# A change to a kernel

A Trainium2 kernel in Tile. Each change is traced through the code before it is run; then its result is given, and at the end why.

## The inputs

From the reference program:

~~~python
D_MODEL = 1024
BATCH = 1
SEQ = 512
DEPTH = 1
HEAD_DIM = 64
D_ATTN = D_MODEL // 2
D_RWKV = D_MODEL - D_ATTN
N_Q_HEADS = D_ATTN // HEAD_DIM
N_KV_HEADS = max(1, N_Q_HEADS // 4)
Q_PER_KV = N_Q_HEADS // N_KV_HEADS
D_KV = N_KV_HEADS * HEAD_DIM
WINDOW = 128
BLOCK = 128
N_BUCKETS = 32
MAX_DISTANCE = 128
N_RWKV_HEADS = D_RWKV // HEAD_DIM
LORA_DECAY = 64
LORA_ICLR = 64
LORA_GATE = 128
RWKV_COLS = 3 * D_RWKV + LORA_DECAY + LORA_ICLR + LORA_GATE
RWKV_SPLITS = (D_RWKV, 2 * D_RWKV, 3 * D_RWKV, 3 * D_RWKV + LORA_DECAY, 3 * D_RWKV + LORA_DECAY + LORA_ICLR)
D_IN = D_ATTN + 2 * D_KV + RWKV_COLS
D_FF = 4 * D_MODEL
CONV_WIDTH = 3
NORM_EPS = 1e-6
GN_EPS = 64e-5
NEG_INF = -1e30
DEPTH_2 = 2
ROT_DIM = HEAD_DIM // 4
ROPE_THETA = 500000.0
Q_BLOCK = 128
EPS = 1e-6
FOX_HEADS = D_MODEL // (2 * HEAD_DIM)
FOX_WIDTH = FOX_HEADS * HEAD_DIM
FOX_FGATE_BIAS = 3.0
DIFF_V_DIM = 2 * HEAD_DIM
DIFF_HEADS = D_MODEL // (2 * DIFF_V_DIM)
DSA_NOPE = HEAD_DIM - ROT_DIM
def setup_inputs(seed=0):
    out = dict(first_inputs(seed))
    for name, value in second_inputs(seed + 1).items():
        if name != "x":
            out[name + "_2"] = value
    return out
def setup_inputs(seed=0):
    import zlib
    import numpy as np
    out = dict(_drawn_inputs(seed))
    spreads = {}
    factors = {'norm_mix_post': 2.691,
     'norm_ffn_pre': 2.943,
     'norm_ffn_post': 3.988,
     'sinks': 4.297,
     'ln_x_g': 3.039,
     'attn_norm_2': 3.798,
     'ffn_norm_2': 4.288,
     'final_norm_2': 2.848,
     'ev_fgate_b_2': 5.496,
     'ev_lambda_q1_2': 3.653,
     'ev_lambda_k1_2': 2.684,
     'ev_subln_2': 7.25,
     'od_kv_norm_2': 8.0,
     'ffn_conv_b_2': 4.213}
    for name, (base, spread) in spreads.items():
        noise = np.random.default_rng([zlib.crc32(name.encode()), seed]).standard_normal(out[name].shape)
        drawn = base * np.exp(spread * noise) if base else spread * noise
        out[name] = __import__('jax').numpy.asarray(drawn.astype(out[name].dtype))
    for name, factor in factors.items():
        out[name] = (out[name] * factor).astype(out[name].dtype)
    return out
~~~

## The kernel

This version passes the check below. Parts that the changes do not touch are left out, as marked.

~~~python
import math
from contextlib import ExitStack, contextmanager
import numpy as np
import concourse.bass as bass
import concourse.tile as tile
from concourse import mybir
from concourse._compat import with_exitstack
F32 = mybir.dt.float32
F32R = mybir.dt.float32r
BF16 = mybir.dt.bfloat16
I32 = mybir.dt.int32
AF = mybir.ActivationFunctionType
OP = mybir.AluOpType
AX = mybir.AxisListType
PSUM = bass.MemoryType.PSUM
DRAM = bass.MemoryType.DRAM
CFG = {'order': 'D0 PK A0 D1 Q0 Q1 I0 A1 I1 J0 B0 Q2 S0 Q3 D2 A2 J1 I2 S1 B1 S2 J2 D3 s0 S3 A3 I3 r1 J3 s2 s1 B2 s3 B3 r0 r2 r3 F', 'inv': 'VVVV', 'rt': 'G', 'bt': 'G', 'bh': 'G', 'kh': 'G', 'kk': 'V', 't1': 'V', 'th': 'G', 'at': 'A', 'ti': 'A', 'sh': 'V', 'bb': 'bbbs', 'ob': 'onno', 'fa': 2, 'oa': 2, 'yc': [1, 1], 'xc': [1, 1], 'xa': ['GVGGGGVV', 'GVGGVGGV'], 'ev': 0, 'mb': 'qqb', 'fb': 'qqb', 'rc': 1, 'xm': [('ld', 'cs', 'th', 'dec')], 'xf': [('z', 'z', 'z', 'z')], 'mp': 'on', 'fp': 'os', 'rkv': 5, 'wo0': 0, 'wo1': 0, 'up': 0, 'wi': 0, 'spare': '', 'ahead': 'bno|a', 'hpi': 200, 'uact': 'A'}
P = 128
S = 512
D = 1024
NB = 4
HD = 64
NEG = -1e30
GONE = -3e38
KAPPA = math.exp(-0.5)
ROT = 16
INV_FREQ = np.array([1.0, 0.1939227432012558, 0.03760603070259094, 0.007292664609849453,
                     0.0014142135623842478, 0.00027424818836152554, 5.3182957344688475e-05,
                     1.0313385246263351e-05], np.float32)
TWO_PI_PARTS = (6.25, 0.033203125, -1.8e-05)
# ... lines 31 to 37 left out
GLOBAL = {"x": 8, "hh": 8, "hl": 8, "nsq": 2, "bc": 1}
BANKS = dict(q=2, b=1, n=1, a=1, o=1)
PAIRS = 1
PV = {}
def _pv_layout():
    at = 0
    for name, n in (("n_mix_pre", 8), ("n_mix_post", 8), ("n_ffn_pre", 8), ("n_ffn_post", 8), ("shift", 14),
                    ("w0", 4), ("a0", 4), ("k_k", 4), ("k_a", 4), ("r_k", 4), ("ln_g", 4), ("ln_b", 4),
                    ("attn_n0", 8), ("attn_n1", 8), ("ffn_n0", 8), ("ffn_n1", 8), ("final", 8),
                    ("subln", 1), ("kvn", 1), ("cw1", 256), ("cw2", 176), ("cw3", 176)):
        PV[name] = at
        at += n
    return at
NPV = _pv_layout()
class K:
    def __init__(self, tc, ctx, dbg):
        self.tc, self.nc, self.dbg = tc, tc.nc, dbg or {}
        self.c = ctx.enter_context(tc.tile_pool(name="cst", bufs=1))
        self.xp = ctx.enter_context(tc.tile_pool(name="xp", bufs=1))
        self.w = ctx.enter_context(tc.tile_pool(name="w", bufs=1))
        self.ps = ctx.enter_context(tc.tile_pool(name="ps", bufs=1, space=PSUM))
        self.dr = ctx.enter_context(tc.tile_pool(name="dr", bufs=1, space=DRAM))
        self.n = self.nq = self.nt = self.ns = 0
        self.pairs = None
        self.held = False
        self.spread = False
    @contextmanager
    def phase(self, name, bufs):
        with self.tc.tile_pool(name=name, bufs=1) as self.t:
            self.bufs = bufs
            yield
    def slot(self, name, shape=(P, S), dt=F32, tag=None):
        self.n += 1
        tag = tag or name
        if tag in GLOBAL:
            return self.xp.tile(list(shape), dt, name=f"{name}_{self.n}", tag=tag, bufs=GLOBAL[tag])
        return self.t.tile(list(shape), dt, name=f"{name}_{self.n}", tag=tag, bufs=self.bufs.get(tag, 1))
    def small(self, name, n, dt=F32):
        self.n += 1
        return self.t.tile([P, n], dt, name=f"{name}_{self.n}", tag="s_" + name, bufs=self.bufs.get("s_" + name, 2))
    def bank(self, tag):
        if tag == "s":
            return self.pss()
        if PAIRS == 2 and tag in "ab":
            return self.pairs[1][:, "ab".index(tag)]
        self.n += 1
        return self.ps.tile([P, S], F32, name=f"{tag}_{self.n}", tag=tag, bufs=BANKS[tag])
    def psq(self):
        self.nq += 1
        return self.bank("b" if self.spread and not self.held and self.nq % 3 == 0 else "q")
    def pss(self):
        self.ns += 1
        if self.pairs is None:
            return self.p1.tile([P, S], F32, name=f"s_{self.ns}", tag="s", bufs=2)
        return self.pairs[0][:, self.ns % 2]
    def pair(self):
        self.ns += 1
        return self.pairs[self.ns % PAIRS]
    def pstr(self, tag="tr"):
        if tag == "tr":
            self.nt += 1
            tag = "n" if self.held else "na"[self.nt % 2]
        return self.bank(tag)
    def pso(self):
        return self.bank("o")
    def const(self, name, ap, dt=F32):
        t = self.c.tile(list(ap.shape), ap.dtype, name=name)
        self.nc.sync.dma_start(t, ap)
        if dt != ap.dtype:
            u = self.c.tile(list(ap.shape), dt, name=name + "c")
            self.nc.vector.tensor_copy(u, t)
            return u
        return t
    def dump(self, name, ap):
        if name in self.dbg:
            self.nc.sync.dma_start(self.dbg[name], ap)
    def split(self, x, name):
        nc = self.nc
        hi, lo = self.slot(name + "h", dt=F32R), self.slot(name + "l", dt=F32R)
        nc.scalar.activation(hi, x, AF.Copy)
        nc.vector.tensor_tensor(lo, x, hi.bitcast(F32), op=OP.subtract)
        return hi, lo
    def rsqrt(self, v, n):
        nc = self.nc
        i, y, h, t = self.small("ri", n, I32), self.small("ry", n), self.small("rh", n), self.small("rt", n)
        nc.vector.tensor_scalar(i, v.bitcast(I32), 1, None, op0=OP.logical_shift_right)
        nc.vector.tensor_scalar(y.bitcast(I32), i, -1, 0x5F3759DF, op0=OP.mult, op1=OP.add)
        nc.vector.tensor_scalar(h, v, -0.5, None, op0=OP.mult)
        for _ in range(3):
            nc.vector.tensor_tensor(t, y, y, op=OP.mult)
            nc.vector.tensor_tensor(t, t, h, op=OP.mult)
            nc.vector.scalar_tensor_tensor(y, t, 1.5, y, op0=OP.add, op1=OP.mult)
        return y
    def bcast_rows(self, y, ptag="tr"):
        q = self.pstr(ptag)
        for b in range(y.shape[1]):
            self.nc.tensor.transpose(q[:, b * P:(b + 1) * P], y[:, b:b + 1].to_broadcast([P, P]), self.ident)
        return q
# ... lines 136 to 148 left out
    def sums(self, ss, b0, heads):
        for b in range(heads[0].shape[1] // P):
            for i, sq in enumerate(heads):
                self.nc.tensor.matmul(ss[:, b0 + b:b0 + b + 1], sq[:, b * P:(b + 1) * P], self.ones[:, 0:1],
                                      start=(i == 0), stop=(i == len(heads) - 1))
    def inv_norm(self, ss, nb, n, eps, ptag="tr"):
        v = self.small("v", nb)
        self.nc.vector.tensor_scalar(v, ss[:, :nb], 1.0 / n, eps, op0=OP.mult, op1=OP.add)
        return self.bcast_rows(self.rsqrt(v, nb), ptag)
    def inv_rms(self, xs, eps, ptag="tr", chains=1, spare=None):
        ss = self.pstr(ptag)
        nb = xs[0].shape[1] // P
        self.sums(ss, 0, self.squares(xs, chains, spare))
        return self.inv_norm(ss, nb, len(xs) * P, eps, ptag)[:, :nb * P]
    def scaled_tiles(self):
        return [(self.slot("hh", dt=F32R), self.slot("hl", dt=F32R)) for _ in range(8)]
    def scale(self, x, t, gm, cols=(0, S)):
        nc = self.nc
        c0, c1 = cols
        hi, lo = (u[:, c0:c1] for u in t)
        nc.scalar.activation(hi, x[:, c0:c1], AF.Identity, scale=gm)
        nc.vector.scalar_tensor_tensor(lo, x[:, c0:c1], gm, hi.bitcast(F32), op0=OP.mult, op1=OP.subtract)
    def scaled(self, xs, g):
        out = self.scaled_tiles()
        for m, x in enumerate(xs):
            self.scale(x, out[m], self.pv[:, g + m:g + m + 1])
        return out
    def rstd(self, xs, ptag="tr", chains=1, spare=None):
        return self.keep(self.inv_rms(xs, 1e-6, ptag, chains, spare))
    def keep(self, q):
        bc = self.slot("bc")
        self.nc.scalar.activation(bc, q, AF.Copy)
        return bc
    def stream(self, ap):
        return Stream(self, ap)
    def dense(self, q, st, rhs):
        self.denses([q], [st], rhs)
# ... lines 186 to 198 left out
    def proj(self, st, rhs):
        if st.ready:
            return st.ready.pop(0)
        q = self.psq()
        self.dense(q, st, rhs)
        return q
    def ahead(self, st, rhs, n, banks=()):
        for q in [self.psq() for _ in range(n)] + [self.bank(b) for b in banks]:
            self.dense(q, st, rhs)
            st.ready.append(q)
    def to_rows(self, x, name, ptag="tr"):
        nc = self.nc
        q = self.pstr(ptag)
        for b in range(NB):
            nc.tensor.transpose(q[:, b * P:(b + 1) * P], x[:, b * P:(b + 1) * P], self.ident)
        o = self.slot(name)
        nc.scalar.activation(o, q, AF.Copy)
        return o
    def ffn(self, x, h, up, down, cw, nf, chunks, act, done, bc=None, parts=((0, S),), mid=None, before=None, after=None):
# ... lines 218 to 221 left out
        acc = {}
        for ci, (f0, f1) in enumerate(chunks):
# ... lines 224 to 244 left out
            if ci == len(chunks) - 1:
                i0 = down.i
                for i, cols in enumerate(parts):
# ... lines 248 to 250 left out
                    for m in range(8):
                        q = self.psq()
                        self.denses([q], [down], g, cols)
                        done(m, q[:, cols[0]:cols[1]], acc[m][:, cols[0]:cols[1]], cols)
                    if after:
                        after(i, cols)
                break
            for m in range(8):
                q = self.psq()
                self.dense(q, down, g)
                if ci == 0:
                    acc[m] = self.slot("acc")
                    nc.scalar.activation(acc[m], q, AF.Copy)
                else:
                    nc.vector.tensor_tensor(acc[m], acc[m], q, op=OP.add)
class Fill:
    def __init__(self, k):
        self.k, self.tasks, self.late, self.cur, self.left = k, [], [], None, 0
    def add(self, task, steps):
        self.tasks.append(task)
        self.left += steps
    def later(self, n, fn):
        self.late.append([n, fn])
    def project(self, st, rhs, finish, steps=8):
        k = self.k
        def task():
            if st.ready:
                q = st.ready.pop(0)
            else:
                q = k.psq()
                for i in range(steps):
                    k.denses([q], [st], rhs() if callable(rhs) else rhs, ks=(i,))
                    yield
            finish(q)
        self.add(task, 0 if len(st.ready) > len(self.tasks) else steps)
    def step(self):
# ... lines 287 to 291 left out
        while True:
            if self.cur is None:
                if not self.tasks:
                    return False
                self.cur = self.tasks.pop(0)()
            try:
                next(self.cur)
# ... lines 299 to 302 left out
    def run(self, n):
        while n >= 1:
            self.step()
            n -= 1
    def until(self, done):
        n = 0
        while not done():
            self.step()
            n += 1
            assert n < 200
    def drain(self):
        while self.step() or self.late:
            pass
class Pace:
    def __init__(self, fill):
        self.fill, self.due = fill, 0.0
    def __call__(self, n):
        self.due += n
        while self.due >= 1:
            self.fill.step()
            self.due -= 1
class Stream:
    def __init__(self, k, ap):
        self.pool = 0
        self.k, self.ap, self.i, self.cur, self.ready, self.raw, self.units = k, ap, 0, None, [], None, []
    def fetch(self):
        k = self.k
        k.n += 1
        raw = k.w.tile([P, 8, P], F32, name=f"raw_{k.n}", tag="raw", bufs=3)
        k.nc.sync.dma_start(raw, self.ap[self.i // 8 + len(self.units)])
        self.raw = raw
    def take(self):
        r = self.i % 8
        if r == 0:
            self.cur = self.units.pop(0) if self.units else self.unit()
        self.i += 1
        n = 8 // len(self.cur[0])
        return tuple(w[r // n][:, r % n] for w in self.cur)
    def prepare(self, slots):
        for tags in slots:
            self.units.append(self.unit(tags))
    def unit(self, tags=None):
        k, nc = self.k, self.k.nc
        if self.raw is None:
            self.fetch()
        raw, self.raw = self.raw, None
        if tags:
            hi, lo = ([k.slot("xw", (P, 4, P), F32R, tag=t) for t in ts] for ts in (tags[:2], tags[2:]))
        else:
            hi = [k.w.tile([P, 8, P], F32R, name=f"wh_{k.n}", tag="wh", bufs=2)]
            lo = [k.w.tile([P, 8, P], F32R, name=f"wl_{k.n}", tag="wl", bufs=2)]
        n = 8 // len(hi)
        for i, (a, b) in enumerate(zip(hi, lo)):
            part = raw[:, i * n:(i + 1) * n]
            nc.scalar.activation(a, part, AF.Copy)
            (nc.gpsimd if self.pool > 0 else nc.vector).tensor_tensor(b, part, a.bitcast(F32), op=OP.subtract)
        self.pool -= 1
        return hi, lo
HALVES = ((0, S // 2), (S // 2, S))
EV_LEAD, EV_RATE = 24, 5
OD_RATE, OD_RATE2 = 6, 4
def post_add(k, x, y, g, eps, cols, h, g2, i):
    nc = k.nc
    bc = k.inv_rms(y, eps, chains=CFG["yc"][i])
    def apply():
        for m in range(8):
            yc, xc = y[m], x[m][:, cols[0]:cols[1]]
            nc.vector.scalar_tensor_tensor(yc, yc, k.pv[:, g + m:g + m + 1], bc, op0=OP.mult, op1=OP.mult)
            (nc.vector if CFG["xa"][i][m] == "V" else nc.gpsimd).tensor_tensor(xc, xc, yc, op=OP.add)
            k.scale(x[m], h[m], k.pv[:, g2 + m:g2 + m + 1], cols)
    return apply
def boundary(k, x, h, st, applies, banks, tags, post, more=None):
# ... lines 375 to 377 left out
    for i, cols in enumerate(HALVES):
# ... lines 379 to 381 left out
        if more:
            more(cols)
        heads.append(k.squares([t[:, c0:c1] for t in x], CFG["xc"][i], tags[i]))
    st.ready += qs
    ss = k.pstr()
# ... lines 387 to 393 left out
def first_block(k, I, ctx):
    with k.phase("m1", dict(M1, rkv=CFG["rkv"])), k.tc.tile_pool(name="ps1", bufs=1, space=PSUM) as k.p1:
        x, h, up, bc = first_mixer(k, I)
    ps2 = ctx.enter_context(k.tc.tile_pool(name="ps2", bufs=1, space=PSUM))
    k.pairs = [ps2.tile([P, 2, S], F32, name=f"s{i}") for i in range(PAIRS)]
# ... lines 399 to 401 left out
    k.c = ctx.enter_context(k.tc.tile_pool(name="cst2", bufs=1))
    with k.phase("f1", F1):
        y, applies, nxt, carry = [], [], [], []
        def done(m, q, acc, cols):
            nc.vector.tensor_tensor(acc, acc, q, op=OP.add)
            if cols == HALVES[0]:
                y.append([acc])
            else:
                y[m].append(acc)
        def mid():
            rope_tables(k, I, "z")
            carry.append(gate_weights(k, I))
        def before(i):
            if i == 1:
                nxt.append(k.stream(I["ev_w_in"]))
                nxt[1].pool = CFG["ev"]
                nxt[1].prepare(CFG["xf"])
        def after(i, cols):
            if i == 0:
                nxt.append(k.scaled_tiles())
            applies.append(post_add(k, x, [t[i] for t in y], PV["n_ffn_post"], 1e-6, cols, nxt[0], PV["attn_n0"], i))
        down = k.stream(I["w_ffn_down"])
        k.ffn(x, h, up, down, PV["cw1"], act=AF.Gelu_apprx_tanh, done=done, bc=bc, parts=HALVES, mid=mid, before=before, after=after, **FFN1)
# ... lines 425 to 430 left out
def gate_weights(k, I):
    nc = k.nc
    wf = k.slot("wf", (P, 8, 8))
    nc.sync.dma_start(wf, I["ev_w_f"])
    wz = k.slot("wz", (P, 8, P), F32R)
    nc.gpsimd.memset(wz.bitcast(F32), 0.0)
    nc.scalar.activation(wz[:, :, 0:8], wf, AF.Copy)
    nc.vector.tensor_tensor(wz[:, :, 8:16], wf, wz[:, :, 0:8].bitcast(F32), op=OP.subtract)
    return wz
def gate_dense(k, q, wz, h, cols):
    c0, c1 = cols
    for kk in range(8):
        for i in range(2):
            k.nc.tensor.matmul(q[:, c0:c1], wz[:, kk], h[kk][i][:, c0:c1], start=(kk == 0 and i == 0), stop=(kk == 7 and i == 1))
def load_x(k, I):
    x = []
    for m in range(8):
        t = k.slot("x")
        k.nc.sync.dma_start(t, I["x"][:, m])
        x.append(t)
    return x
def first_mixer(k, I):
    nc = k.nc
    pv = k.pv
    C = 64
    def pcol(name, i):
        return pv[:, PV[name] + i:PV[name] + i + 1]
# ... lines 458 to 470 left out
    h = k.scaled(x0, PV["n_mix_pre"])
    k.ahead(st, h, 2, banks=list(CFG["ahead"].split("|")[0]))
    nc.sync.dma_start(k.pv[:, PV["cw1"]:], I["pv"][:, PV["cw1"]:])
    hbc = k.rstd(x0, "s", CFG["rc"], CFG["spare"] or None)
    k.ahead(st, h, 0, banks=list((CFG["ahead"] + "|").split("|")[1]))
    lora = k.slot("lora")
    nc.sync.dma_start(lora, I["lora"])
# ... lines 478 to 488 left out
    oT, SW = {}, {}
    def swa_proj():
        SW["k"] = evac(k, k.proj(st, h), "swk", hbc)
        v = evac(k, k.proj(st, h), "u", hbc)
        SW["v"] = k.to_rows(v, "swv", "a")
    def swa_q(j):
        SW["q", j] = evac(k, k.proj(st, h), "swq", hbc, 0.125)
    def swa_table():
# ... lines 497 to 505 left out
        scr = k.dr.tile([8, 384], F32, name="relscr")
        nc.gpsimd.dma_start(scr, vec[:8, :384])
        J = k.slot("J", (P, P))
# ... lines 509 to 511 left out
        SW.update(sink=sk, J=J, scr=scr)
    def shifted(i, name):
        q = k.proj(st, h)
        u = k.slot("u")
        nc.vector.tensor_tensor(u, q, hbc, op=OP.mult)
        y = k.slot(name)
        nc.scalar.activation(y, u, AF.Identity, scale=om[:, i:i + 1])
        nc.vector.scalar_tensor_tensor(y[:, 1:], u[:, :S - 1], pcol("shift", i), y[:, 1:], op0=OP.mult, op1=OP.add)
        return y
# ... lines 521 to 526 left out
    R = {}
    def E(n, i=0):
        return dict(V=nc.vector, G=nc.gpsimd, A=nc.scalar)[CFG[n][i]]
    def chunks(t):
        return t.rearrange("p (c t) -> p c t", t=C)
    DP = {}
    def stage_d(j):
        DP[j] = shifted(j, "rkv"), shifted(4 + j, "rkv"), shifted(8 + j, "rkv")
    def stage_a(j):
# ... lines 536 to 585 left out
        last = dec3[:, :, C - 1:C].to_broadcast([P, 8, C])
# ... lines 587 to 593 left out
        before, upto = msk[:, 0:1].to_broadcast([P, 2, C]), msk[:, None, 1:2].to_broadcast([P, 2, 2, C])
# ... lines 595 to 612 left out
        X = [k.slot("x", (P, 4, 2, 64)) for _ in range(2)]
        q = k.pss()
        at = cs
        (nc.scalar.activation(chunks(at), at3, AF.Copy) if CFG["at"] == "A" else E("at").tensor_copy(chunks(at), at3))
# ... lines 617 to 627 left out
    def inverse_rows(j):
        s2 = k.dr.tile([4, 32, 8, 32], F32, name=f"s2_{j}")
        M, T = k.slot("invm", (P, 32, 32)), k.slot("invt", (P, 8, 32))
# ... lines 631 to 644 left out
        RT = k.slot("RT", (P, 8, P))
# ... lines 646 to 649 left out
    def b_bank(j):
        return CFG["bb"][j]
    def o_bank(j):
        return CFG["ob"][j]
    def inverse_join(j):
# ... lines 655 to 665 left out
        Q = k.slot("rq", (P, 8, 32))
# ... lines 667 to 680 left out
    RW = {}
    F = [k.slot("F", (P, 4, P)) for _ in range(2)]
    for f in F:
        nc.gpsimd.memset(f, 0.0)
    def stage_b(j):
        r = R[j]
        aq, vt, bht, kht, ar = r["aq"], r["vt"], r["bht"], r["kht"], r["ar"]
        WU = r["X"]
# ... lines 689 to 800 left out
        def values(b, s):
            k0 = max(b - 1, 0)
            nn = b + 1 - k0
            nk = nn * P
            q = k.pstr("a")
            for g in range(2):
                for kb in range(nn):
                    nc.tensor.transpose(q[:, (g * nn + kb) * P:(g * nn + kb + 1) * P], s[:, g, kb * P:(kb + 1) * P], k.ident)
            pT = k.slot("swp")
            nc.scalar.activation(pT[:, :2 * nk], q[:, :2 * nk], AF.Copy)
            for g in range(2):
                for kb in range(nn):
                    nc.tensor.matmul(o[:, (2 * b + g) * 64:(2 * b + g + 1) * 64], pT[:, (g * nn + kb) * P:(g * nn + kb + 1) * P],
                                     vt[:, (k0 + kb) * P + 64 * g:(k0 + kb) * P + 64 * g + 64], start=(kb == 0), stop=(kb == nn - 1))
# ... lines 815 to 830 left out
    wo = k.stream(I["w_out"])
    y = []
    def out_first():
        rhs = [oT[j] for j in range(6)]
        for m in range(8):
            q = k.proj(wo, rhs)
            t = k.slot(("u", "u", "rkv", "rkv", "rkv", "rkv", "rkv", "kti")[m])
            nc.scalar.activation(t, q, AF.Copy)
            y.append(t)
# ... lines 840 to 883 left out
def rope_tables(k, I, tag):
    nc = k.nc
    k.caus = k.const("caus", I["c_caus"])
    k.causb = k.c.tile([P, P], BF16, name="causb")
    nc.vector.tensor_copy(k.causb, k.caus)
    k.tri = k.const("tri", I["c_tri"])
    k.strictb = k.c.tile([P, P], BF16, name="strictb")
# ... lines 891 to 901 left out
    k.cos, k.sin = k.c.tile([P, S], F32, name="cosT"), k.c.tile([P, S], F32, name="sinT")
    nc.scalar.activation(k.sin, ang, AF.Sin, scale=inv[:, 1:2])
    nc.scalar.activation(t, ang, AF.Abs)
    half = k.c.tile([P, 1], F32, name="halfpi")
# ... lines 906 to 909 left out
def _two_pi():
    parts, rest = [], 2 * math.pi
    for _ in range(3):
        m, e = math.frexp(rest)
        c = math.ldexp(math.floor(m * 256), e - 8)
        parts.append(c)
        rest -= c
    parts.append(rest)
    return parts
def rope(k, q, name, bc, scale=None):
    nc = k.nc
    x = evac(k, q, "pre", bc, scale)
    q = k.pstr()
    nc.tensor.matmul(q, k.rot, x, start=True, stop=True)
    t, u = k.slot("rtmp"), k.slot(name)
    nc.vector.tensor_tensor(t, q, k.sin, op=OP.mult)
    nc.gpsimd.tensor_tensor(u, x, k.cos, op=OP.mult)
    nc.vector.tensor_tensor(u, u, t, op=OP.add)
    return u
def evac(k, q, name, bc, scale=None):
    t = k.slot(name)
    if scale is None:
        k.nc.vector.tensor_tensor(t, q, bc, op=OP.mult)
    else:
        k.nc.vector.scalar_tensor_tensor(t, q, scale, bc, op0=OP.mult, op1=OP.mult)
    return t
def plain(k, q, name):
    t = k.slot(name)
    k.nc.scalar.activation(t, q, AF.Copy)
    return t
def scores(k, qq, qt, kt, b, alone=False):
    n = (b + 1) * P
    for hh in range(2):
        hs = slice(64 * hh, 64 * hh + 64)
        k.nc.tensor.matmul(qq[:, hh, :n], qt[hs, b * P:(b + 1) * P], kt[hs, :n], start=True, stop=alone)
def masks(k, qq, mask, at, n):
    for hh in range(2):
        k.nc.tensor.matmul(qq[:, hh, at:n], k.identb, mask, start=False, stop=True)
def rows_T(k, p, b, i, tag="pT"):
    nc = k.nc
    q = k.pstr()
    for kb in range(b + 1):
        nc.tensor.transpose(q[:, kb * P:(kb + 1) * P], p[:, kb * P:(kb + 1) * P], k.ident)
    t = k.slot(tag)
    n = (b + 1) * P
    if i % 2:
        nc.vector.tensor_copy(t[:, :n], q[:, :n])
    else:
        nc.scalar.activation(t[:, :n], q[:, :n], AF.Copy)
    return t
def put_T(k, p, b, i, pt, both=False):
    nc = k.nc
    q = k.pstr()
    for kb in range(b + 1):
        nc.tensor.transpose(q[:, kb * P:(kb + 1) * P], p[:, kb * P:(kb + 1) * P], k.ident)
    dst, src = pt[:, b:4 * b + 1:3], q[:, :(b + 1) * P].rearrange("p (c t) -> p c t", t=P)
    if i % 2 and not both:
        nc.vector.tensor_copy(dst, src)
    else:
        nc.scalar.activation(dst, src, AF.Copy)
def values(k, pts, v):
    o = k.pso()
    for kb in range(NB):
        for hh in range(2):
            k.nc.tensor.matmul(o[64 * hh:64 * hh + 64, kb * P:], v(kb, hh), pts[hh][:, 4 * kb:3 * kb + NB].rearrange("p c t -> p (c t)"), start=(kb == 0),
                               stop=(kb == NB - 1), skip_group_check=True)
    return o
def divided(k, o, ls, name, later, put):
    nc = k.nc
    rl = k.small("rl", 8)
    nc.vector.reciprocal(rl, ls)
    wide = k.slot("wide", (P, 8, 64))
    nc.gpsimd.tensor_copy(wide, rl[:, :, None].to_broadcast([P, 8, 64]))
    def turn():
        q = k.pstr()
        for b in range(NB):
            nc.tensor.transpose(q[:, b * P:(b + 1) * P], wide[:, 2 * b:2 * b + 2].rearrange("p a d -> p (a d)"), k.ident)
        w = k.slot("wide")
        nc.scalar.activation(w, q, AF.Copy)
        t = k.slot(name)
        nc.vector.tensor_tensor(t, o, w, op=OP.mult)
        put(t)
    later(4, turn)
def rows_late(k, fill, x, name, put):
    def turn():
        put(k.to_rows(x, name))
    fill.later(3, turn)
def rope_late(k, fill, q, name, bc, scale, put):
    nc = k.nc
    x = evac(k, q, "pre", bc, scale)
    def turn():
        q = k.pstr()
        nc.tensor.matmul(q, k.rot, x, start=True, stop=True)
        t, u = k.slot("rtmp"), k.slot(name)
        nc.vector.tensor_tensor(t, q, k.sin, op=OP.mult)
        nc.gpsimd.tensor_tensor(u, x, k.cos, op=OP.mult)
        nc.vector.tensor_tensor(u, u, t, op=OP.add)
        put(u)
    fill.later(3, turn)
def project_out(k, w, x, oT, parts, name):
    wo = k.stream(w)
    for part in parts:
        for m in range(8):
            q = k.proj(wo, [oT[j] for j in part])
            k.nc.vector.tensor_tensor(x[m], x[m], q, op=OP.add)
    for m in range(8):
        k.dump(f"{name}_{m}", x[m])
def even_layer(k, I, x, h, st, bc, q):
    nc = k.nc
    if h is None:
# ... lines 1020 to 1025 left out
        bc = k.rstd(x)
    oT = {}
    ft = k.slot("ft")
    nc.vector.tensor_tensor(ft[:16], q[:16], bc[:16], op=OP.mult)
# ... lines 1030 to 1039 left out
    nc.vector.tensor_tensor(z3, zr3[:, :, 0:8], zr3[:, :, 8:16], op=OP.add)
    nc.vector.tensor_tensor(z3, z3, fb[:, None, :].to_broadcast([P, NB, 8]), op=OP.add)
    az, e, den, s1, s2, lf = (k.small(n, 32) for n in ("az", "e", "den", "s1", "s2", "lf"))
    nc.vector.scalar_tensor_tensor(az, z, -1.0, z, op0=OP.mult, op1=OP.min)
# ... lines 1044 to 1066 left out
    CL, CR = [], []
    for g in range(2):
# ... lines 1069 to 1076 left out
        for src, dst in ((L, CL), (Rr, CR)):
# ... lines 1078 to 1081 left out
            nc.scalar.activation(t, q, AF.Copy)
            dst.append(t)
    fill = Fill(k)
    pace = Pace(fill)
    qkv = [{} for _ in range(8)]
    def fox_proj(j):
        fill.project(st, h, lambda q: qkv[j].update(q=evac(k, q, "aq", bc, 0.125)))
        fill.project(st, h, lambda q: qkv[j].update(k=evac(k, q, "ak", bc)))
        fill.project(st, h, lambda q: rows_late(k, fill, evac(k, q, "av", bc), "avt", lambda v: qkv[j].update(v=v)))
    def fox(j, n_fill):
        qt, kt, vt = (qkv[j][c] for c in "qkv")
        ls8 = k.small("ls8", 8)
        pts = [k.slot("PT", (P, 13, P)) for _ in range(2)]
        for b in range(NB):
            n = (b + 1) * P
            qq = k.pair()
            scores(k, qq, qt, kt, b)
            for hh in range(2):
                g, i = divmod(2 * j + hh, 4)
                nc.tensor.matmul(qq[:, hh, :n], CL[g][32 * i:32 * i + 32, b * P:(b + 1) * P], CR[g][32 * i:32 * i + 32, :n],
                                 start=False, stop=False, tile_position=(32 * i, 0))
            masks(k, qq, k.causb, b * P, n)
            nm = k.small("nm", 2)
            nc.vector.tensor_reduce(nm, qq[:, :, :n], axis=AX.X, op=OP.max, negate=True)
            ps = []
            for hh in range(2):
                p = k.slot("p")
                nc.scalar.activation(p[:, :n], qq[:, hh, :n], AF.Exp, bias=nm[:, hh:hh + 1], accum_out=ls8[:, 2 * b + hh:2 * b + hh + 1])
                ps.append(p)
            pace(n_fill)
            for hh in range(2):
                put_T(k, ps[hh], b, 2 * b + hh, pts[hh])
        def out():
            o = values(k, pts, lambda kb, hh: vt[:, kb * P + 64 * hh:kb * P + 64 * hh + 64])
            divided(k, o, ls8, "ot", fill.later, lambda t: oT.update({j: t}))
        fill.later(3, out)
    lv = k.slot("lv", (P, 4, 64))
    nc.sync.dma_start(lv.rearrange("p a b -> p (a b)"), I["lam"].partition_broadcast(P))
    pr, l2, lam = k.slot("pr", (P, 2, 64)), k.small("l2", 2), k.small("lam", 1)
    nc.vector.tensor_tensor(pr, lv[:, 0:4:2], lv[:, 1:4:2], op=OP.mult)
    nc.vector.tensor_reduce(l2, pr, axis=AX.X, op=OP.add)
    nc.scalar.activation(l2, l2, AF.Exp)
    lam_init = 0.8 - 0.6 * math.exp(-0.3 * 0)
    nc.vector.tensor_tensor(lam, l2[:, 1:2], l2[:, 0:1], op=OP.subtract)
    nc.vector.tensor_scalar(lam, lam, lam_init, None, op0=OP.subtract)
    sub = k.small("sub", 1)
    nc.vector.tensor_scalar(sub, pv1(k, "subln"), 1.0 - lam_init, None, op0=OP.mult)
    def diff_proj(j):
        fill.project(st, h, lambda q: rope_late(k, fill, q, "aq", bc, 0.125, lambda t: qkv[4 + j].update(q=t)))
        fill.project(st, h, lambda q: rope_late(k, fill, q, "ak", bc, None, lambda t: qkv[4 + j].update(k=t)))
        fill.project(st, h, lambda q: rows_late(k, fill, evac(k, q, "av", bc), "avt", lambda v: qkv[4 + j].update(v=v)))
    def diff(j, n_fill):
        qt, kt, vt = (qkv[4 + j][c] for c in "qkv")
        ls1 = k.small("ls1", 4)
        o = k.pso()
        def av(b, pT):
            for kb in range(b + 1):
                nc.tensor.matmul(o[:, b * P:(b + 1) * P], pT[:, kb * P:(kb + 1) * P], vt[:, kb * P:(kb + 1) * P],
                                 start=(kb == 0), stop=(kb == b))
            if b == NB - 1:
                finish()
        def turned(b, p):
            pT = rows_T(k, p, b, b)
            fill.later(3, lambda: av(b, pT))
        def finish():
            rl = k.small("rl", 4)
            nc.vector.reciprocal(rl, ls1)
            t = k.slot("on", (P, NB, P))
            nc.vector.tensor_tensor(t, o.rearrange("p (b d) -> p b d", d=P), rl[:, :, None].to_broadcast([P, NB, P]), op=OP.mult)
            sq, va = k.slot("osq", (P, NB, P)), k.small("va", 4)
            for b in range(NB):
                nc.scalar.activation(sq[:, b], t[:, b], AF.Square, accum_out=va[:, b:b + 1])
            nc.vector.tensor_scalar(va, va, 1.0 / P, 1e-6, op0=OP.mult, op1=OP.add)
            y = k.rsqrt(va, 4)
            nc.vector.tensor_tensor(t, t, y[:, :, None].to_broadcast([P, NB, P]), op=OP.mult)
            def turn():
                q = k.pstr()
                for b in range(NB):
                    nc.tensor.transpose(q[:, b * P:(b + 1) * P], t[:, b], k.ident)
                if j < 3:
                    ot = k.slot("ot")
                    nc.scalar.activation(ot, q, AF.Identity, scale=sub)
                else:
                    hi, lo = k.slot("hh", dt=F32R), k.slot("hl", dt=F32R)
                    nc.scalar.activation(hi, q, AF.Identity, scale=sub)
                    nc.vector.scalar_tensor_tensor(lo, q, sub, hi.bitcast(F32), op0=OP.mult, op1=OP.subtract)
                    ot = hi, lo
                oT[4 + j] = ot
            fill.later(9, turn)
        last = None
        for b in range(NB):
            n = (b + 1) * P
            ps, l12 = [], k.small("l12", 2)
            qq = k.pair()
            scores(k, qq, qt, kt, b)
            masks(k, qq, k.causb, b * P, n)
            nm = k.small("nm", 2)
            nc.vector.tensor_reduce(nm, qq[:, :, :n], axis=AX.X, op=OP.max, negate=True)
            for hh in range(2):
                p = k.slot("p")
                nc.scalar.activation(p[:, :n], qq[:, hh, :n], AF.Exp, bias=nm[:, hh:hh + 1],
                                     accum_out=(ls1[:, b:b + 1] if hh == 0 else l12[:, 1:2]))
                ps.append(p)
            nc.vector.reciprocal(l12[:, 0:1], l12[:, 1:2])
            nc.vector.tensor_tensor(l12[:, 0:1], l12[:, 0:1], ls1[:, b:b + 1], op=OP.mult)
            nc.vector.tensor_tensor(l12[:, 0:1], l12[:, 0:1], lam, op=OP.mult)
            nc.vector.scalar_tensor_tensor(ps[0][:, :n], ps[1][:, :n], l12[:, 0:1], ps[0][:, :n], op0=OP.mult, op1=OP.add)
            pace(n_fill / 2)
            if last:
                turned(*last)
            pace(n_fill / 2)
            last = b, ps[0]
        fill.later(2, lambda: turned(*last))
    with k.tc.manual_schedule(engines={mybir.EngineType.PE}):
        for j in range(4):
            fox_proj(j)
        for j in range(4):
            diff_proj(j)
        wo = k.stream(I["ev_w_out"])
        sp = {}
        def halves(part):
            if part[0] not in sp:
                sp[part[0]] = [k.split(oT[j], "h") if j < 7 else oT[j] for j in part]
            return sp[part[0]]
        def outp(part, m):
            def add(q):
                nc.vector.tensor_tensor(x[m], x[m], q, op=OP.add)
            fill.project(wo, lambda: halves(part), add, 4)
        for m in range(8):
            outp(range(4), m)
        fill.run(EV_LEAD)
        for j in range(4):
            fill.until(lambda: len(qkv[j]) == 3)
            fox(j, EV_RATE)
        for j in range(4):
            fill.until(lambda: len(qkv[4 + j]) == 3)
            if j == 3:
                fill.until(lambda: 3 in oT)
            diff(j, EV_RATE)
        fill.until(lambda: 7 in oT)
        for m in range(8):
            outp(range(4, 8), m)
        fill.drain()
    for m in range(8):
        k.dump(f"x3_{m}", x[m])
def pv1(k, name, i=0):
    return k.pv[:, PV[name] + i:PV[name] + i + 1]
def odd_layer(k, I, x):
# ... lines 1230 to 1233 left out
    bc = k.rstd(x)
    oT = {}
    t0 = rope(k, k.proj(st, h), "t0", bc)
    ikd = k.slot("kf")
# ... lines 1238 to 1246 left out
    for b in range(1, NB):
        n = (b + 1) * P
        sc = k.slot("isc")
        for i in range(4):
            if i % 2 == 0:
                qq, rl = k.pair(), k.slot("irl", (P, 2, S))
                scores(k, qq, iq[i // 2], ikd, b, True)
                nc.scalar.activation(rl[:, :, :n], qq[:, :, :n], AF.Relu)
            r, w = rl[:, i % 2, :n], iw[:, 4 * b + i:4 * b + i + 1]
            if i == 0:
                nc.vector.tensor_scalar(sc[:, :n], r, w, None, op0=OP.mult)
# ... lines 1258 to 1269 left out
    for j in range(4):
        q = k.pstr()
        nc.tensor.matmul(q, wuk[:, j], ckv, start=True, stop=False)
        nc.tensor.matmul(q, skr, t0, start=False, stop=True)
        kfull.append(plain(k, q, "kf"))
    vd = []
    for b in range(NB):
        q = k.pstr()
        nc.tensor.matmul(q, ckv[:, b * P:(b + 1) * P], wuv, start=True, stop=True)
        vd.append(plain(k, q, "vd"))
    rounds = []
    def topk(b):
        n = (b + 1) * P
        sc = sel[b]
        def one(r):
            m8 = k.small("m8", 8)
            nc.vector.max(out=m8, in_=sc[:, :n])
            nc.vector.match_replace(out=sc[:, :n], in_to_replace=m8, in_values=sc[:, :n], imm_value=GONE)
            if r == 15:
                sb = k.slot("selb", (P, S), BF16)
                nc.vector.tensor_scalar(sb[:, :n], sc[:, :n], GONE, NEG, op0=OP.not_equal, op1=OP.mult)
                sel[b] = sb
        rounds.extend((lambda r=r: one(r)) for r in range(16))
    def pick(n):
        for _ in range(min(n, len(rounds))):
            rounds.pop(0)()
    fill = Fill(k)
    pace = Pace(fill)
    qkv, cq = [{} for _ in range(4)], {}
    def sb_proj(j):
        fill.project(st, h, lambda q: qkv[j].update(q=evac(k, q, "sq", bc, 0.125)))
        fill.project(st, h, lambda q: qkv[j].update(k=evac(k, q, "sk", bc)))
        fill.project(st, h, lambda q: rows_late(k, fill, evac(k, q, "sv", bc), "svt", lambda v: qkv[j].update(v=v)))
    def cq_proj(j):
        fill.project(st, h, lambda q: rope_late(k, fill, q, "cq", bc, 0.125, lambda t: cq.update({j: t})))
    def stick(j, n_fill):
        qt, kt, vt = (qkv[j][c] for c in "qkv")
        pts = [k.slot("PT", (P, 13, P)) for _ in range(2)]
        last = []
        def turned():
            b, a = last.pop(0)
            for hh in range(2):
                put_T(k, a[:, hh], b, 2 * b + hh, pts[hh], True)
        for b in range(NB):
            n = (b + 1) * P
            qq = k.pair()
            scores(k, qq, qt, kt, b)
            masks(k, qq, k.strictb, b * P, n)
            a, r = k.slot("e", (P, 2, S)), k.slot("sg", (P, 2, S))
            nc.scalar.activation(r[:, :, :n], qq[:, :, :n], AF.Sigmoid, scale=-1.0)
            nc.scalar.activation(a[:, :, :n], qq[:, :, :n], AF.Sigmoid)
            for hh in range(2):
                back = r[:, hh, n - 1:0:-1]
                nc.vector.tensor_tensor_scan(back, back, back, 1.0, op0=OP.mult, op1=OP.min)
                nc.gpsimd.tensor_tensor(a[:, hh, :n - 1], a[:, hh, :n - 1], r[:, hh, 1:n], op=OP.mult)
            last.append((b, a))
            pick(2)
            pace(n_fill / 2)
            if b:
                turned()
            pace(n_fill / 2)
        def out():
            o = values(k, pts, lambda kb, hh: vt[:, kb * P + 64 * hh:kb * P + 64 * hh + 64])
            oT[4 + j] = k.split(plain(k, o, "ot"), "h") if j == 3 else plain(k, o, "ot")
        def end():
            turned()
            fill.later(3, out)
        fill.later(n_fill // 2 + 2, end)
    def dsa(j, n_fill):
        qt, kt = cq[j], kfull[j]
        ls8 = k.small("ls8", 8)
        pts = [k.slot("PT", (P, 13, P)) for _ in range(2)]
        last = []
        def turned():
            b, p = last.pop(0)
            for hh in range(2):
                put_T(k, p[:, hh], b, 2 * b + hh, pts[hh])
        for b in range(NB):
            n = (b + 1) * P
            qq = k.pair()
            scores(k, qq, qt, kt, b)
            masks(k, qq, sel[b][:, :n] if b else k.causb, 0, n)
            nm = k.small("nm", 2)
            nc.vector.tensor_reduce(nm, qq[:, :, :n], axis=AX.X, op=OP.max, negate=True)
            p = k.slot("e", (P, 2, S))
            for hh in range(2):
                nc.scalar.activation(p[:, hh, :n], qq[:, hh, :n], AF.Exp, bias=nm[:, hh:hh + 1], accum_out=ls8[:, 2 * b + hh:2 * b + hh + 1])
            last.append((b, p))
            pace(n_fill / 2)
            if b:
                turned()
            pace(n_fill / 2)
        def out():
            o = values(k, pts, lambda kb, hh: vd[kb][:, (2 * j + hh) * 64:(2 * j + hh + 1) * 64])
            divided(k, o, ls8, "on", fill.later, lambda t: oT.update({j: k.split(t, "h")}))
        def end():
            turned()
            fill.later(2, out)
        fill.later(2, end)
    for j in range(1, 4):
        topk(j)
    with k.tc.manual_schedule(engines={mybir.EngineType.PE}):
        for j in range(4):
            sb_proj(j)
        for j in range(4):
            cq_proj(j)
        wo = k.stream(I["od_w_out"])
        def outp(part, m):
            def add(q):
                nc.vector.tensor_tensor(x[m], x[m], q, op=OP.add)
            fill.project(wo, lambda: [oT[j] for j in part], add, 4)
        pick(16)
        for j in range(4):
            fill.until(lambda: len(qkv[j]) == 3)
            stick(j, OD_RATE)
        pick(99)
        fill.until(lambda: 7 in oT)
        for j in range(3):
            oT[4 + j] = k.split(oT[4 + j], "h")
        for m in range(8):
            outp(range(4, 8), m)
        for j in range(4):
            fill.until(lambda: j in cq)
            dsa(j, OD_RATE2)
        fill.until(lambda: 3 in oT)
        for m in range(8):
            outp(range(4), m)
        fill.drain()
    for m in range(8):
        k.dump(f"x5_{m}", x[m])
def ffn2(k, I, x, layer, out=None):
    nc = k.nc
    def done(m, q, acc, cols):
        xc = x[m][:, cols[0]:cols[1]]
        nc.gpsimd.tensor_tensor(xc, xc, acc, op=OP.add)
        nc.vector.tensor_tensor(xc, xc, q, op=OP.add)
        if cols[1] == S:
            k.dump(f"x{4 + 2 * layer}_{m}", x[m])
    applies = []
    def after(i, cols):
        c0, c1 = cols
        bc = k.inv_rms([t[:, c0:c1] for t in x], 1e-6)
        def apply():
            for m in range(8):
                t = x[m][:, c0:c1]
                nc.vector.scalar_tensor_tensor(t, t, pv1(k, "final", m), bc, op0=OP.mult, op1=OP.mult)
                nc.sync.dma_start(out[:, m, c0:c1], t)
        applies.append(apply)
    k.ffn(x, k.scaled(x, PV[f"ffn_n{layer}"]), k.stream(I[f"ffn_up{layer}"]), k.stream(I[f"ffn_down{layer}"]), PV[f"cw{2 + layer}"], act=AF.Silu,
          done=done, parts=HALVES if out is not None else ((0, S),), after=after if out is not None else None, **FFN2)
    for f in applies:
        f()
def filler(k, size):
    k.n += 1
    t = k.c.tile([P, size // 4], F32, name=f"filler_{k.n}")
    k.nc.gpsimd.memset(t[:, 0:1], 0.0)
@with_exitstack
def net(ctx, tc, I, out, dbg=None, stages=(1, 2, 3)):
# ... lines 1428 to 1430 left out
    k.pv = k.c.tile([P, NPV], F32, name="pv")
    nc.sync.dma_start(k.pv[:, :PV["cw1"]], I["pv"][:, :PV["cw1"]])
    k.ones = k.c.tile([P, P], F32, name="ones")
    nc.gpsimd.memset(k.ones, 1.0)
    k.identb = k.c.tile([P, P], BF16, name="identb")
# ... lines 1436 to 1439 left out
    else:
# ... lines 1441 to 1443 left out
        k.c = ctx.enter_context(tc.tile_pool(name="cst2", bufs=1))
# ... lines 1445 to 1456 left out
    else:
        with k.phase("end", {"y": 3}):
            for m in range(8):
                nc.sync.dma_start(out[:, m], x[m])
def _units(w, cols, rows=None):
    w = np.asarray(w)
    kt = w.shape[0] // P
    parts = []
    for c in cols:
        blk = w[:, c] if len(c) == P else np.concatenate([w[:, c], np.zeros((w.shape[0], P - len(c)), w.dtype)], 1)
        parts.append(blk.reshape(kt, P, P))
    return _pack(np.concatenate(parts))
def _pack(tiles):
    n = len(tiles)
    return np.ascontiguousarray(tiles.reshape(n // 8, 8, P, P).transpose(0, 2, 1, 3))
def _down(w, chunks):
    w = np.asarray(w)
    t = w.reshape(w.shape[0] // P, P, 8, P).transpose(2, 0, 1, 3)
    return _pack(np.concatenate([t[:, a:b].reshape(-1, P, P) for a, b in chunks]))
def layout(inp):
# ... lines 1477 to 1483 left out
    cols = [p0 + 1536 + r(128), p0 + 1664 + r(128)]
    for tok in CFG["order"].split():
        if tok[0] == "D":
            j = int(tok[1])
# ... lines 1488 to 1490 left out
        elif tok[0] == "Q":
            cols.append(head(int(tok[1])))
    out["w_in"] = _units(w, cols)
    wo = a["w_out"][0]
    perm = np.concatenate([head(j) for j in range(4)] + [512 + r(512)])
    out["w_out"] = np.concatenate([_units(wo[perm[h]], [128 * m + r(128) for m in range(8)]) for h in (slice(0, 768), slice(768, 1024))])
    nf = 32
    out["w_ffn_up"] = _units(a["w_ffn_up"][0], [o + 128 * f + r(128) for f in range(nf) for o in (0, 128 * nf)])
# ... lines 1499 to 1504 left out
    halves = lambda w, hs: np.concatenate([_units(w[h], [t(0, m) for m in range(8)]) for h in hs])
# ... lines 1506 to 1578 left out
def kernel(**inputs):
# ... lines 1580 to 1583 left out
    I = {n: nc.dram_tensor(f"in_{n}", v.shape, mybir.dt.from_np(v.dtype), kind="ExternalInput").ap()
         for n, v in arrays.items()}
    out = nc.dram_tensor("out", (P, 8, S), F32, kind="ExternalOutput").ap()
# ... lines 1587 to 1592 left out
~~~

## The check

Each version is built for the chip and then run in the instruction-level simulator with its race detector on. The run must end, and the outputs must be finite and agree with the reference within bounds. A version can fail by a data race, a semaphore race, a deadlock, NaN or inf, wrong values, a read of memory that it has not written, or a refusal by the build. The simulator fills memory that was never written with NaN and refuses most reads of bytes that still belong to an earlier tile. Tile gives a tile its slot at its first write; tiles of one tag take their slots in the order in which the code first writes them, while other ready work may be reordered; a deadlock over slots is found when the kernel is built. The race detector takes semaphore waits and drains, with what follows from them, as order. Queue order serves between TensorE's matmuls and transposes, except in the row-tile case below; on another engine it does not order a compute instruction's write after an earlier compute instruction's read, whatever the distance. It also counts as data races, when nothing orders them, two engines on one PSUM bank and 32-partition quadrant, reads included; two matmuls from different row tiles of one tiling mode into one bank and quadrant; and two Pool instructions in which different Q7 cores both read or both write the same 16 partitions, the cores being counted from each operand's start partition. A wait on an engine's compute instruction covers its earlier compute instructions. Most reads of SBUF or PSUM bytes last written under another tensor's name are refused, padding included.

## Change 1, to the kernel above

~~~diff
--- before.py
+++ after.py
@@ -360,7 +360,7 @@
         return hi, lo
 HALVES = ((0, S // 2), (S // 2, S))
 EV_LEAD, EV_RATE = 24, 5
-OD_RATE, OD_RATE2 = 6, 4
+OD_RATE, OD_RATE2 = 5.5, 2.6
 def post_add(k, x, y, g, eps, cols, h, g2, i):
     nc = k.nc
     bc = k.inv_rms(y, eps, chains=CFG["yc"][i])
@@ -1092,6 +1092,11 @@
         qt, kt, vt = (qkv[j][c] for c in "qkv")
         ls8 = k.small("ls8", 8)
         pts = [k.slot("PT", (P, 13, P)) for _ in range(2)]
+        last = []
+        def turned():
+            b, ps = last.pop(0)
+            for hh in range(2):
+                put_T(k, ps[hh], b, 2 * b + hh, pts[hh])
         for b in range(NB):
             n = (b + 1) * P
             qq = k.pair()
@@ -1108,13 +1113,18 @@
                 p = k.slot("p")
                 nc.scalar.activation(p[:, :n], qq[:, hh, :n], AF.Exp, bias=nm[:, hh:hh + 1], accum_out=ls8[:, 2 * b + hh:2 * b + hh + 1])
                 ps.append(p)
-            pace(n_fill)
-            for hh in range(2):
-                put_T(k, ps[hh], b, 2 * b + hh, pts[hh])
+            last.append((b, ps))
+            pace(n_fill / 2)
+            if b:
+                turned()
+            pace(n_fill / 2)
         def out():
             o = values(k, pts, lambda kb, hh: vt[:, kb * P + 64 * hh:kb * P + 64 * hh + 64])
-            divided(k, o, ls8, "ot", fill.later, lambda t: oT.update({j: t}))
-        fill.later(3, out)
+            divided(k, o, ls8, "ot", fill.later, lambda t: oT.update({j: k.split(t, "h")}))
+        def end():
+            turned()
+            fill.later(2, out)
+        fill.later(2, end)
     lv = k.slot("lv", (P, 4, 64))
     nc.sync.dma_start(lv.rearrange("p a b -> p (a b)"), I["lam"].partition_broadcast(P))
     pr, l2, lam = k.slot("pr", (P, 2, 64)), k.small("l2", 2), k.small("lam", 1)
@@ -1133,8 +1143,11 @@
     def diff(j, n_fill):
         qt, kt, vt = (qkv[4 + j][c] for c in "qkv")
         ls1 = k.small("ls1", 4)
-        o = k.pso()
+        acc = []
         def av(b, pT):
+            if b == 0:
+                acc.append(k.pso())
+            o = acc[0]
             for kb in range(b + 1):
                 nc.tensor.matmul(o[:, b * P:(b + 1) * P], pT[:, kb * P:(kb + 1) * P], vt[:, kb * P:(kb + 1) * P],
                                  start=(kb == 0), stop=(kb == b))
@@ -1147,7 +1160,7 @@
             rl = k.small("rl", 4)
             nc.vector.reciprocal(rl, ls1)
             t = k.slot("on", (P, NB, P))
-            nc.vector.tensor_tensor(t, o.rearrange("p (b d) -> p b d", d=P), rl[:, :, None].to_broadcast([P, NB, P]), op=OP.mult)
+            nc.vector.tensor_tensor(t, acc[0].rearrange("p (b d) -> p b d", d=P), rl[:, :, None].to_broadcast([P, NB, P]), op=OP.mult)
             sq, va = k.slot("osq", (P, NB, P)), k.small("va", 4)
             for b in range(NB):
                 nc.scalar.activation(sq[:, b], t[:, b], AF.Square, accum_out=va[:, b:b + 1])
@@ -1166,7 +1179,7 @@
                     nc.scalar.activation(hi, q, AF.Identity, scale=sub)
                     nc.vector.scalar_tensor_tensor(lo, q, sub, hi.bitcast(F32), op0=OP.mult, op1=OP.subtract)
                     ot = hi, lo
-                oT[4 + j] = ot
+                oT[4 + j] = ot if j == 3 else k.split(ot, "h")
             fill.later(9, turn)
         last = None
         for b in range(NB):
@@ -1198,15 +1211,10 @@
         for j in range(4):
             diff_proj(j)
         wo = k.stream(I["ev_w_out"])
-        sp = {}
-        def halves(part):
-            if part[0] not in sp:
-                sp[part[0]] = [k.split(oT[j], "h") if j < 7 else oT[j] for j in part]
-            return sp[part[0]]
         def outp(part, m):
             def add(q):
                 nc.vector.tensor_tensor(x[m], x[m], q, op=OP.add)
-            fill.project(wo, lambda: halves(part), add, 4)
+            fill.project(wo, lambda: [oT[j] for j in part], add, 4)
         for m in range(8):
             outp(range(4), m)
         fill.run(EV_LEAD)
@@ -1330,11 +1338,14 @@
             pace(n_fill / 2)
         def out():
             o = values(k, pts, lambda kb, hh: vt[:, kb * P + 64 * hh:kb * P + 64 * hh + 64])
-            oT[4 + j] = k.split(plain(k, o, "ot"), "h") if j == 3 else plain(k, o, "ot")
+            oT[4 + j] = k.split(plain(k, o, "ot"), "h")
+            if j == 3:
+                for m in range(8):
+                    outp(range(4, 8), m)
         def end():
             turned()
-            fill.later(3, out)
-        fill.later(n_fill // 2 + 2, end)
+            fill.later(2, out)
+        fill.later(2, end)
     def dsa(j, n_fill):
         qt, kt = cq[j], kfull[j]
         ls8 = k.small("ls8", 8)
@@ -1364,7 +1375,7 @@
             divided(k, o, ls8, "on", fill.later, lambda t: oT.update({j: k.split(t, "h")}))
         def end():
             turned()
-            fill.later(2, out)
+            fill.later(1, out)
         fill.later(2, end)
     for j in range(1, 4):
         topk(j)
@@ -1383,11 +1394,6 @@
             fill.until(lambda: len(qkv[j]) == 3)
             stick(j, OD_RATE)
         pick(99)
-        fill.until(lambda: 7 in oT)
-        for j in range(3):
-            oT[4 + j] = k.split(oT[4 + j], "h")
-        for m in range(8):
-            outp(range(4, 8), m)
         for j in range(4):
             fill.until(lambda: j in cq)
             dsa(j, OD_RATE2)
~~~

### Trace

1. The hunks, in diff order.
- `OD_RATE, OD_RATE2 = 5.5, 2.6`: paces of `stick` and `dsa`.
- `fox`: `put_T` of block b moves behind the scores of b+1. It touches tags `p` and `PT` and banks n/a. `end` is at 2, `out` at 2 more, and `put` now splits (tags `hh`, `hl`).
- `diff`: `k.pso()` moves into `av` at b == 0; `finish` reads `acc[0]`. The last `turn` splits for j < 3.
- Even `outp`: `halves` is gone and rhs is `[oT[j] for j in part]`.
- `stick.out`: always splits; at j == 3 it queues `outp(range(4, 8), m)`. `end` at 2, `out` at 2.
- `dsa.end`: `out` after 1 instead of 2.
- Odd main part: the wait for `7 in oT`, the late splits and the late `outp` go.

2. Step arithmetic. A projection task yields 8 times and its `finish` runs in the step that starts the next task. Task 3 finishes at step 25, so its `later(3)` lands at about 28. The body of `step` is partly left out, so `later` counts are taken as plus or minus one. Any tasks served from `st.ready` shift both versions alike.

3. `fox`, Python side. b=0 appends (0, ps) and does not turn; b=1 appends 1 and turns 0; b=3 turns 2; `end` pops 3. Every `pts` block is written before `values` reads it. `last` and `turned` belong to one call, so fox j+1 does not mix with fox j.

4. Can `p` deadlock with PE in code order? The count for `p` is not printed, so take the tightest, 2. Exp of b+1 then waits for the transposes of b. PE order is scores(b+1), fill, transposes(b), fill, scores(b+2). Only scores(b+2) needs the single pair, which exp(b+1) frees, and the transposes it needs stand earlier. Across heads, exp(0) of j+1 waits for `end`, issued about 2 steps on; scores(1) follows 5 steps of pace. No cycle.

5. `PT` across fox heads: `out` lands at step 4 and the next head's first `put_T` at 7.5 steps. `values` is earlier on PE. `ls8` has 2 buffers; `reciprocal` of head j is traced long before head j+2 writes. Closed.

6. Bank `o`, one buffer. After fox 3's loop `end` comes at 2 steps, `values` at 4, and `turn` at 8 multiplies `o` out. Diff 0 starts no earlier than the end of that loop, `turned(0)` comes after 7 steps and `av(0)` 3 later, at 10 or more. The gap of at least 2 keeps `turn` first. Each later diff finishes 5 steps after its loop; the next `av(0)` comes at 10 or more. Since a slot is given at first write, moving `pso()` changes nothing in slot order. `av` runs b = 0, 1, 2, 3, so `acc[0]` exists before use.

7. The early split in the even layer is the main question. `hh` and `hl` have 8 buffers, all held by `h`. The split of fox 0 is traced while projections still read `h`. Its first write must wait until PE has finished its last reads of one `h` tile. Does PE wait for that split before those reads end? The only PE readers of the split are `outp(range(4), m)`, queued after all 24 projections. The hi activation and lo subtract sit on ScalarE and VectorE, where other ready work may be placed first. PE itself is not blocked.

8. What does the waiting split hold? Its source, tag `ot`. While the projections run the live ones are fox 0 to 3 and diff 0: five. Before the change those same five lived at least until `halves` ran for part 0 to 3, and diff 0 until it ran for part 4 to 7. A smaller count would already have blocked the transposes' bank while the projections ran. The hold is no longer than before. Closed by `fill.project(st, h, ...)` preceding `outp` in the task list.

9. Order and count in `hh`: formerly fox 4, diff 3, then diff 0 to 2; now fox 4, diff 0 to 2, diff 3. Eight either way, one per `h` tile, and none needs another split's release. The next taker is `scaled` in `ffn2`, after `drain`. `3 in oT` holds well before the first `outp` step, so the list in `outp` finds its keys. Part 4 to 7 is queued after `fill.until(lambda: 7 in oT)`. All entries are (hi, lo) pairs, as `halves` gave.

10. Odd layer, names. `outp` and `wo` are locals of `odd_layer`, assigned in the `with` body before any `stick` call, so the closure resolves. `n_fill // 2 + 2` with 5.5 would have been a float; the line is gone. `pace` accepts fractions.

11. Odd steps: stick 0 starts at 28 and ends at 50; `until` reaches 52, then 76 and 100; stick 3 ends at 122. Pace is 4 × 22 = 88 steps, remainder 0. `end` is at 124, `out` at 126, which sets `oT[7]` and queues eight tasks behind `cq_proj`, whose last matmul is step 128. Keys 4 to 7 exist, and the splits take `h[0..3]` after step 128 at the latest. PE needs them only from 129. The four `ot` tiles were live together before too: the old j == 3 tile existed beside three unsplit ones.

12. Does dsa 0 outrun stick 3? Paces 1.3 + 1.3 + 1.3 = 3.9 give 3 steps, so `turned()` of block 0 is issued after step 125, before `values` of stick 3 at 126. With only two `PT` slots the copies wait for those `values`. The transposes fill n and a and wait; the next PE work is a projection step and `values`, which use q and o only. The rope turns fall at 124 and 132, so no `pstr` lies between. `values` frees `PT`, copies proceed. With a later count one longer, `out` at 127 or 128 still precedes the next `turned`. No cycle, and the slot wait orders the overwrite.

13. Between dsa heads: cumulative pace gives 10, 20 and 31 steps; the next head's first turn is 4 steps in, `out` is at 3. Bank `o`: `out` 135, `turn` 139, next `out` 145. Tag `e`: the previous head's last tile is freed by `end` within about 2 steps, before scores of b=2 need the pair. Their splits take `h[4..7]`, free after 128.

14. `outp` during dsa adds into `x[m]`; `h`, `bc` and the index scores no longer read x, and tracked dependencies order it. The wo units follow st's in the task order, so `wh` and `wl` rotate as before. `sel[b]` is complete because `pick(99)` remains. `until(lambda: 3 in oT)` may run with no tasks; `drain`'s `or self.late` implies an empty step still advances late work.

15. Weighing: the arithmetic is unchanged, only its order. The riskiest access is the early `k.split(t, "h")` into slots still held by `h`; it is closed because PE reads those splits only after the last projection. Second is `PT` between stick 3 and dsa 0, closed in step 12. Unprinted buffer counts leave some deadlock risk. The forecast is a pass.

Verdict before the run: it passes the check (chance of passing: 86 in 100).

### Result

The version passed the check. It also gave the right result on a Trainium2 chip.

## Why change 1 passed

A near version deadlocked:

~~~text
DeadlockException: Deadlock detected!
Tile wh_2306_15164 (needed by I-15166, InstActivation from kernel.py::357) is waiting for a slot of tag 'wh' of pool 'w' (bufs=2); all of that tag's slots are held by wh_2257_14941, wh_2282_15052.
Tile raw_2392_15553 (needed by I-15554, InstDMACopy from kernel.py::332) is waiting for a slot of tag 'raw' of pool 'w' (bufs=3); all of that tag's slots are held by raw_2306_15162, raw_2332_15282, raw_2352_15380.
Tile PT_2260_14953 (needed by I-14993, InstTensorCopy from kernel.py::967) is waiting for a slot of tag 'PT' of pool 'm3' (bufs=3); all of that tag's slots are held by PT_2212_14717, PT_2213_14718, PT_2259_14952.
[cut]
~~~

From that version to this one:

~~~diff
--- before.py
+++ after.py
@@ -1144,6 +1144,9 @@
         qt, kt, vt = (qkv[4 + j][c] for c in "qkv")
         ls1 = k.small("ls1", 4)
-        o = k.pso()
+        acc = []
         def av(b, pT):
+            if b == 0:
+                acc.append(k.pso())
+            o = acc[0]
             for kb in range(b + 1):
                 nc.tensor.matmul(o[:, b * P:(b + 1) * P], pT[:, kb * P:(kb + 1) * P], vt[:, kb * P:(kb + 1) * P],
@@ -1158,5 +1161,5 @@
             nc.vector.reciprocal(rl, ls1)
             t = k.slot("on", (P, NB, P))
-            nc.vector.tensor_tensor(t, o.rearrange("p (b d) -> p b d", d=P), rl[:, :, None].to_broadcast([P, NB, P]), op=OP.mult)
+            nc.vector.tensor_tensor(t, acc[0].rearrange("p (b d) -> p b d", d=P), rl[:, :, None].to_broadcast([P, NB, P]), op=OP.mult)
             sq, va = k.slot("osq", (P, NB, P)), k.small("va", 4)
             for b in range(NB):
@@ -1342,6 +1345,6 @@
         def end():
             turned()
-            fill.later(3, out)
-        fill.later(n_fill // 2 + 2, end)
+            fill.later(2, out)
+        fill.later(2, end)
     def dsa(j, n_fill):
         qt, kt = cq[j], kfull[j]
~~~

The tight place is the handover from `stick` 3 to `dsa` 0, now that `fill.until(lambda: 7 in oT)` no longer stands between them. `PT` has three slots, by the message. In the near version, `fill.later(n_fill // 2 + 2, end)` gives 4 steps and `out` 3 more, while the first `turned` of `dsa` comes after 3 steps (1.3 × 3 = 3.9).

The message shows the rest. `PT_2212` and `PT_2213` are likely the pair of `stick` 3, and `PT_2259` and `PT_2260` that of `dsa` 0: in `m3` only `dsa` reaches the `tensor_copy` of `put_T`, since `stick` passes `both=True`. The copy into `PT_2260` waits and keeps one of the single n and a banks. The last transposes of `stick` 3 need that bank, and its `values`, which would free the pair, stands behind them on TensorE. The `wh` and `raw` waits likely follow.

Here `fill.later(2, end)` puts those transposes before `dsa`'s first turn. `values`, 4 steps in, needs only bank o. Its operands are complete, so it runs and frees `PT`. The `pso()` hunks move no first write, so they leave slot order alone.

The trace in hindsight. Step 12 decided it: `end` at 124, `dsa`'s first turn after 125, `values` at 126, no `pstr` between. The recount agrees (88 steps of pace, then 3). Its "only two `PT` slots" was a tighter assumption than the three in the message, and the conclusion holds for both. Step 15 ranked the early split above this handover, although the near run failed at the handover. Steps 2 and 14 rested on the partly left-out `step`, and step 4 on an unprinted count for `p`. The result settles their deadlock doubts, and the early splits into `hh` and `hl`. Step 6 rightly held that moving `pso()` changes nothing in slot order.

To carry over. When a change removes a wait between two loops that share slots of one tag, and PE follows code order, count the deferred steps: where the old loop's last transposes need the same bank, they must be issued before the new loop's first copy can hold that transpose bank while it waits for those slots. Then check that the releasing matmul needs no bank held that way.
